# A change to a kernel

A Trainium2 kernel in raw Bass. Each change is traced through the code before it is run; then its result is given, and at the end why.

## The inputs

From the reference program:

~~~python
D_MODEL = 1024
BATCH = 1
SEQ = 256
DEPTH = 2
DEC_BATCH = 8
DEC_SEQ = 4
PAST_LEN = 1024
PAGE_SIZE = 128
HEAD_DIM = 64
MIX_W = D_MODEL
CONV_CH = MIX_W // 4
CONV_WIDTH = 31
ATTN_GROUPS = ((128, 1), (512, 4), (2048, 16))
HEADS_PER_GROUP = (MIX_W - CONV_CH) // 2 // HEAD_DIM // len(ATTN_GROUPS)
ATTN_HEADS = HEADS_PER_GROUP * len(ATTN_GROUPS)
ATTN_W = ATTN_HEADS * HEAD_DIM
ATTN_SCALE = HEAD_DIM ** -0.5
RWKV_HEADS = (MIX_W - CONV_CH - ATTN_W) // HEAD_DIM
RWKV_W = RWKV_HEADS * HEAD_DIM
LORA_DECAY = 64
LORA_AAA = 64
LORA_GATE = 128
LNX_EPS = 64e-5
ROPE_THETA = 10000.0
MEM_TOKENS = 256
XATTN_HEADS = 4
XATTN_HEAD_DIM = D_MODEL // XATTN_HEADS
D_FF = 2816
NORM_EPS = 1e-6
A_COLS = 2 * CONV_CH
B_COLS = 3 * ATTN_W
C_COLS = 3 * RWKV_W + LORA_DECAY + LORA_AAA + LORA_GATE
IN_COLS = A_COLS + B_COLS + C_COLS
F32 = jnp.float32
kernel_name = 'hymba_conv_dilated_rwkv7_macaron_step'
~~~

The reference program's inputs, by name, type and shape:

~~~text
x_prompt: float32 [1, 256, 1024]
x_sample: float32 [8, 4, 1024]
cache_conv: float32 [2, 8, 30, 256]
cache_win1_k: float32 [2, 8, 128, 2, 64]
cache_win1_v: float32 [2, 8, 128, 2, 64]
cache_win2_k: float32 [2, 8, 512, 2, 64]
cache_win2_v: float32 [2, 8, 512, 2, 64]
cache_win3_k: float32 [2, 8, 1024, 2, 64]
cache_win3_v: float32 [2, 8, 1024, 2, 64]
state_shift: float32 [2, 8, 1408]
state_wkv: float32 [2, 8, 6, 64, 64]
cache_mem_k: float32 [2, 8, 256, 4, 256]
cache_mem_v: float32 [2, 8, 256, 4, 256]
mem_prompt: float32 [1, 256, 1024]
ffn1_norm: float32 [2, 1024]
ffn1_w_gate: float32 [2, 1024, 2816]
ffn1_w_up: float32 [2, 1024, 2816]
ffn1_w_down: float32 [2, 2816, 1024]
mix_norm: float32 [2, 1024]
w_in: float32 [2, 1024, 3072]
w_out: float32 [2, 1024, 1024]
conv_w: float32 [2, 31, 256]
conv_b: float32 [2, 256]
conv_ln_g: float32 [2, 256]
conv_ln_b: float32 [2, 256]
rwkv_shift_mix: float32 [2, 1408]
rwkv_w0: float32 [2, 384]
rwkv_w_up: float32 [2, 64, 384]
rwkv_a0: float32 [2, 384]
rwkv_a_up: float32 [2, 64, 384]
rwkv_g_up: float32 [2, 128, 384]
rwkv_k_k: float32 [2, 384]
rwkv_k_a: float32 [2, 384]
rwkv_r_k: float32 [2, 6, 64]
rwkv_lnx_g: float32 [2, 384]
rwkv_lnx_b: float32 [2, 384]
xattn_norm: float32 [2, 1024]
mem_norm: float32 [2, 1024]
xattn_w_q: float32 [2, 1024, 1024]
xattn_w_kv: float32 [2, 1024, 2048]
xattn_w_o: float32 [2, 1024, 1024]
ffn2_norm: float32 [2, 1024]
ffn2_w_gate: float32 [2, 1024, 2816]
ffn2_w_up: float32 [2, 1024, 2816]
ffn2_w_down: float32 [2, 2816, 1024]
final_norm: float32 [1024]
~~~

## The kernel

This version passes the check below. Parts that the changes do not touch are left out, as marked.

~~~python
from contextlib import ExitStack
import numpy as np
import concourse.bass as bass
from concourse import mybir
F32 = mybir.dt.float32
F32R = mybir.dt.float32r
ALU = mybir.AluOpType
ACT = mybir.ActivationFunctionType
AX_X = mybir.AxisListType.X
P = 128
DEPTH, D_MODEL, D_FF = 2, 1024, 2816
TP, DEC_BATCH, DEC_SEQ = 256, 8, 4
TS = DEC_BATCH * DEC_SEQ
T = TP + TS
PAST_LEN = 1024
MEM = 256
KT = D_MODEL // P
FT = D_FF // P
HD = 64
# ... lines 20 to 22 left out
G = len(GROUPS)
CACHED = tuple(min(w, PAST_LEN) for w, _ in GROUPS)
ATTN_SCALE, X_SCALE = HD ** -0.5, 256 ** -0.5
NORM_EPS, CONV_EPS, LNX_EPS = 1e-6, 1e-5, 64e-5
# ... lines 27 to 33 stand in the diff
IN_CUT = (18, 20)
C_LO, C_G, C_K, C_R, C_V = 0, 1, 2, 5, 8
NC_TILES = 11
IN_TILES = 24
# ... lines 38 to 71 left out
for _name, _n in (("ffn1", 8), ("mix", 8), ("xattn", 8), ("mem", 8), ("ffn2", 8), ("final", 8), ("conv_w", 2 * TAPS),
                  ("conv_b", 2), ("conv_g", 2), ("conv_beta", 2), ("shift", NC_TILES), ("w0", J), ("a0", J),
                  ("k_k", J), ("k_a", J), ("r_k", J), ("lnx_g", J), ("lnx_b", J), ("state_shift", NC_TILES * 8),
                  ("lora", 2 * J * P)):
    PAR[_name] = NPAR
# ... lines 77 to 83 stand in the diff
def constants():
    c = np.zeros((P, NCON), np.float32)
    def put(name, a, rows=P):
        a = np.asarray(a, np.float32).reshape(rows, -1)
        c[:rows, CON[name]:CON[name] + a.shape[1]] = a
    i = np.arange(P)
    put("ident", np.eye(P))
    put("ones", np.ones((P, P)))
    put("heads", i[:, None] // HD == i[None] // HD)
    turn = np.zeros((P, P))
    for m in range(P):
        turn[m + 32 if m % HD < 32 else m - 32, m] = -1.0 if m % HD < 32 else 1.0
    put("turn", turn)
    half = HD // 2
    inv = np.power(np.float32(10000.0), -np.arange(half, dtype=np.float32) / np.float32(half)).astype(np.float32)
    pos = np.concatenate([np.arange(TP), np.tile(PAST_LEN + np.arange(DEC_SEQ), DEC_BATCH)]).astype(np.float32)
    ang = (inv[i % half][:, None] * pos[None]).astype(np.float32)
    put("cos", np.cos(ang))
    put("sin", np.sin(ang))
    mask = np.full((P, 2, G, TP), NEG)
    for qt in range(2):
        q = qt * P + i[:, None]
        k = np.arange(TP)[None]
        for g, (win, dil) in enumerate(GROUPS):
            mask[:, qt, g][(q >= k) & (q - k <= win) & ((q - k) % dil == 0)] = 0
    put("mask", mask)
# ... lines 110 to 116 left out
            ms[b, :, t, 0, P + DEC_SEQ * b:P + DEC_SEQ * b + t + 1] = 0
            ms[b, :, t, 1:, P + DEC_SEQ * b + t] = 0
    put("mask_s", ms.reshape(4, 2, 8, -1).transpose(1, 0, 2, 3), rows=64)
# ... lines 120 to 127 stand in the diff
    small = [level(1), level(2), level(1).T, same & (t < s), same & (t <= s), same & (t <= s)]
    put("s_masks", np.concatenate([m[:TS, :TS] for m in small], 1), rows=TS)
    put("s_batch", i[:TS, None] // DEC_SEQ == np.arange(DEC_BATCH)[None], rows=TS)
# ... lines 131 to 133 left out
    put("scan", keep)
    return c
class Line:
    def __init__(self, sem, known):
        self.sem, self.n, self.at, self.last = sem, 0, {}, None
        self.known, self.total = known if known else ({}, 1)
    def done(self, ins, name=None):
        if ins is not self.last:
            self.n += 1
            ins.then_inc(self.sem, 1)
            self.last = ins
        if name is not None:
            assert self.at.setdefault(name, self.n) == self.n, name
        return ins
    def begin_layer(self):
        self.n = 0
    def per_layer(self):
        return max((c for name, c in self.at.items() if name[0] != "final"), default=0)
    def value(self, l, name):
        return l * self.total + (self.total + (self.known.get(name, 1) if self.known else 1))
# ... lines 154 to 157 left out
def program(nc, x_in, mem_in, stream, small, consts, conv_hist, wkv_in, copies, outs, known=None):
    (y_out, conv_out, kv_out, shift_out, wkv_p_out, wkv_s_out, memk_out, memv_out) = outs
    known = known or {}
    with ExitStack() as ctx:
        def sb(name, shape):
# ... lines 163 to 169 stand in the diff
            return nc.alloc_sbuf_tensor_at(name, shape, F32R, offset=offset)
        h_mem = sb("h_mem", [P, 2, KT, T])
        h_at = nc.sbuf_base - 2 * KT * T * 4
        h, h_free = h_mem[:, 0], h_mem[:, 1]
        h_lo, h_hi = split_at("h_lo", [P, KT, T], h_at), split_at("h_hi", [P, KT, T], h_at + KT * T * 4)
        w_hi = ctx.enter_context(nc.sbuf_tensor("w_hi", [P, NW, UNIT], F32R))
        w_lo = ctx.enter_context(nc.sbuf_tensor("w_lo", [P, NW, UNIT], F32R))
# ... lines 177 to 179 left out
        halves = sb("halves", [P, 2 * J])[:]
# ... lines 181 to 184 left out
        def c(name, n, rows=P, at=0):
            return con[0:rows, CON[name] + at:CON[name] + at + n]
        ident, ones, heads = c("ident", P), c("ones", P), c("heads", P)
        top = [0]
        def take(*dims):
            n = int(np.prod(dims))
            v = arena[:, top[0]:top[0] + n]
            top[0] += n
            assert top[0] <= ARENA, top[0]
            if len(dims) == 1:
                return v
            names = "abcd"[:len(dims)]
            return v.rearrange(f"p ({' '.join(names)}) -> p {' '.join(names)}",
                               **{k: d for k, d in zip(names[1:], dims[1:])})
# ... lines 199 to 228 left out
        xs = take(NC_TILES, T)
# ... lines 230 to 233 left out
        a_p, b_p, k_p, r_p = (take(J, T) for _ in range(4))
        gz, oT = (take(J, T) for _ in range(2))
        bon = h_free[:, 0:J, :]
        turned = h_free[:, J, :]
# ... lines 238 to 244 left out
        ld, cl, w_c, w_p, w_i = (take(J, T) for _ in range(5))
        aa, kk = (take(J, T) for _ in range(2))
        k2 = xs[:, C_K:C_K + J, :]
# ... lines 248 to 261 stand in the diff
        usel, vsel = take(DEC_BATCH, P), take(DEC_BATCH, P)
        sm = take(2, 6, J * TS)
        sy = take(2, J * TS)
# ... lines 265 to 270 left out
        vtok = tok[:, 0:2, :].rearrange("p c (g d) -> p c g d", g=G)
        vtok_s = tok[:, 2, :].rearrange("p (g d) -> p g d", g=G)
        sp_ = take(2, G * TP)
        spT = take(2, G, 2, P)
        qbd = h_free[:, J + 1, 0:G * 64].rearrange("p (g c) -> p g c", g=G)
# ... lines 276 to 290 left out
        tensor_done, vector_done, scalar_done = sem("tensor_done"), sem("vector_done"), sem("scalar_done")
# ... lines 292 to 301 left out
        TL, VL, SL, PL = (Line(s, known.get(n)) for s, n in ((tensor_done, "t"), (vector_done, "v"), (scalar_done, "s"),
                                                             (pool_done, "p")))
        store_known = known.get("stores", {})
        stores = {}
        block = ctx.enter_context(nc.Block())
        @block.sync
        def _(sp):
# ... lines 309 to 314 left out
            for l in range(DEPTH):
                for n in range(NSLAB):
                    held = n - NSLOT if n >= NSLOT else n + NSLOT * (ROUNDS - (n >= REST))
                    line, name = (VL, ("lo", UNIT_OF_SLAB[held] + 1)) if held in UNIT_OF_SLAB else (TL, ("slab", held))
# ... lines 319 to 323 left out
                    if n % 5 == 4 and n // 5 < len(copies):
                        src, dst = copies[n // 5]
                        sp.dma_start(dst[l], src[l]).then_inc(copied, 16)
            sp.wait_ge(copied, 16 * 6 * DEPTH)
        @block.gpsimd
        def _(pool):
            n_stores = [0]
            def store(dst, src, name):
                pool.dma_start(dst, src).then_inc(stored, 16)
# ... lines 333 to 419 left out
        def _(pe):
# ... lines 421 to 423 left out
            for l in range(DEPTH):
                TL.begin_layer()
                free = [None] * 8
                def claim(b, released_by):
                    if free[b] is not None:
                        pe.wait_ge(*reached(l, *free[b]))
                    free[b] = released_by
# ... lines 431 to 433 left out
                def split(u, k):
                    pe.wait_ge(vector_done, VL.value(l, ("lo", u)))
# ... lines 436 to 449 left out
                def ffn(tag):
# ... lines 451 to 465 left out
                    for q in range(2 * FT):
# ... lines 467 to 472 left out
                        for d in range(4):
# ... lines 474 to 476 left out
                            s_ = slice(d * P, (d + 1) * P)
                            i = mm3(bank[b][:, 0:T], (hi[:, q % 2, s_], lo_[:, q % 2, s_]), (hid_hi[:, t, :], hid_lo[:, t, :]),
# ... lines 479 to 483 left out
                def columns(tag, first, tiles, src, src_name, banks, reader):
                    for t in tiles:
                        b = banks[t % len(banks)]
                        claim(b, reader(t))
                        hi, lo_ = split(first + t, KT)
                        for k in range(KT):
                            if t == 0:
                                pe.wait_ge(*reached(l, *src_name(k)))
                            i = mm3(bank[b][:, 0:src[0].shape[2]], (hi[:, k, :], lo_[:, k, :]), (src[0][:, k, :], src[1][:, k, :]),
# ... lines 493 to 508 left out
                for kind, rows, off, src in ((0, slice(0, 64), 0, tmp[0:64, 0, :]), (1, slice(64, P), 0, xs[64:P, C_LO, :]),
                                             (2, slice(0, P), J * P, xs[:, C_G, :])):
                    for j in range(J):
                        b = (kind * J + j) % 7
                        claim(b, (SL, ("lora", kind, j)))
                        i = mm(bank[b][:, 0:T], lora[rows, off + j * P:off + (j + 1) * P], src, start=True, stop=True)
# ... lines 515 to 521 left out
                for j in range(J):
                    claim(3 + j, (SL, ("bonus", j)))
                    pe.wait_ge(vector_done, VL.value(l, ("rkr", J - 1)))
                    TL.done(mm(bank[3 + j][:, 0:T], heads, oT[:, j, :], start=True, stop=True), ("bonus", j))
                def vt(j, ct):
                    return xs[:, C_V + j, ct * P:(ct + 1) * P] if ct < 2 else xs[:, C_V + j, TP:T]
                def tile(a, j, ct):
                    return a[:, j, ct * P:(ct + 1) * P] if ct < 2 else a[:, j, TP:T]
                def hh_rows(a, hh):
                    return a[hh * HD:(hh + 1) * HD]
                pair_of = ((a_p, b_p), (b_p, a_p), (k_p, a_p), (b_p, r_p), (k_p, r_p))
                def pair(ct, kind, banks):
                    for hh in range(2):
                        claim(banks[hh], (VL, ("pair", ct, kind, hh)))
                    for j in range(J):
                        for hh in range(2):
                            i = mm(bank[banks[hh]][:, j * P:(j + 1) * P], hh_rows(tile(pair_of[kind][0], j, ct), hh),
                                   hh_rows(tile(pair_of[kind][1], j, ct), hh), start=True, stop=True)
                            if j == J - 1:
                                TL.done(i, ("pair", ct, kind, hh))
                def token_rows(ct, kind, b):
                    claim(b, (SL, ("tok", ct, kind)))
                    for j in range(J):
# ... lines 545 to 578 stand in the diff
                    pe.wait_ge(vector_done, VL.value(l, ("pair", ct, 2, 1)))
                    if ct:
                        pe.wait_ge(vector_done, VL.value(l, ("state", 0)))
                    for j in range(J):
                        o = bank[6][:, j * P:(j + 1) * P]
                        if ct:
# ... lines 585 to 601 stand in the diff
                    claim(5, (VL, ("state", ct)))
                    pe.wait_ge(scalar_done, SL.value(l, ("u", ct)))
                    pe.wait_ge(scalar_done, SL.value(l, ("tok", ct, 1)))
                    pe.wait_ge(vector_done, VL.value(l, ("pair", ct, 4, 1)))
                    for j in range(J):
                        o = bank[4][:, j * P:(j + 1) * P]
                        if ct:
                            mm(o, st[:, j * P:(j + 1) * P], tile(r_p, j, ct), start=True, stop=False, skip_group_check=True)
                        for n in range(2):
# ... lines 611 to 621 stand in the diff
                    claim(b, (VL, ("rope", i6)))
                    pe.wait_ge(scalar_done, SL.value(l, ("in", 15 + i6)))
                    i = mm(bank[b][:, 0:T], c("turn", P), qkv[:, i6, :], start=True, stop=True)
                    TL.done(i, ("turn", i6))
# ... lines 626 to 633 stand in the diff
                    if m == 0:
                        pe.wait_ge(vector_done, VL.value(l, "k_and_r"))
                    if m < 3:
# ... lines 637 to 653 stand in the diff
                    turn(i6)
                solved(1)
                for i6 in range(3, 2 * G):
# ... lines 657 to 660 left out
                for kind, (lhs, rhs) in enumerate(((a_p, b_p), (b_p, a_p), (k_p, a_p), (b_p, r_p), (k_p, r_p))):
                    for j in range(J):
                        o = (kind * J + j) * TS
                        for hh in range(2):
                            i = mm(bank[hh][0:TS, o:o + TS], hh_rows(tile(lhs, j, 2), hh), hh_rows(tile(rhs, j, 2), hh),
# ... lines 666 to 668 left out
                for kind, src in enumerate((b_p, k_p, None)):
                    claim(2 + kind, (SL, ("tok", 2, kind)))
                    for j in range(J):
                        s_ = vt(j, 2) if src is None else tile(src, j, 2)
                        i = nc.tensor.transpose(bank[2 + kind][0:TS, j * P:(j + 1) * P], s_, ident)
                    TL.done(i, ("tok", 2, kind))
                claim(5, (SL, "s_r0"))
                pe.wait_ge(wkv_landed, 16 * l + 16)
                for j in range(J):
                    for b_ in range(DEC_BATCH):
                        col = TP + b_ * DEC_SEQ
                        for hh in range(2):
                            i = mm(bank[5][hh * HD:(hh + 1) * HD, j * TS + b_ * DEC_SEQ:j * TS + (b_ + 1) * DEC_SEQ],
                                   hh_rows(wkv_s[:, j, b_], hh), hh_rows(a_p[:, j, col:col + DEC_SEQ], hh), start=True, stop=True)
# ... lines 683 to 687 left out
                for hh in range(2):
                    for j in range(J):
                        s_ = slice(j * TS, (j + 1) * TS)
                        i = mm(bank[0][0:TS, (hh * J + j) * TS:(hh * J + j + 1) * TS], sm[0:TS, hh, 1, s_], sm[0:TS, hh, 2, s_],
# ... lines 692 to 694 left out
                for hh in range(2):
                    for j in range(J):
                        s_ = slice(j * TS, (j + 1) * TS)
                        i = mm(bank[1][0:TS, (hh * J + j) * TS:(hh * J + j + 1) * TS], sm[0:TS, hh, 0, s_], sy[0:TS, hh, s_],
# ... lines 699 to 702 left out
                pe.wait_ge(scalar_done, SL.value(l, ("tok", 2, 2)))
                for j in range(J):
                    o = bank[6][0:TS, j * P:(j + 1) * P]
                    mm(o, tmp_s[:, j * TS:(j + 1) * TS], ident, start=True, stop=False, skip_group_check=True)
                    for hh in range(2):
                        i = mm(o[:, hh * HD:(hh + 1) * HD], sm[0:TS, hh, 3, j * TS:(j + 1) * TS],
                               tok2[0:TS, 2, j * P + hh * HD:j * P + (hh + 1) * HD], start=False, stop=True,
# ... lines 710 to 714 left out
                for j in range(J):
                    for hh in range(2):
                        s_ = slice(j * P + hh * HD, j * P + (hh + 1) * HD)
                        i = mm(bank[7][0:TS, s_], sm[0:TS, hh, 2, j * TS:(j + 1) * TS], rm2[0:TS, s_], start=True, stop=True)
# ... lines 719 to 721 left out
                for j in range(J):
                    for n in range(2):
                        for hh in range(2):
                            s_ = slice(j * P + hh * HD, j * P + (hh + 1) * HD)
                            oo = bank[4][hh * HD:(hh + 1) * HD, j * TS:(j + 1) * TS]
# ... lines 727 to 735 left out
                def next_states(j):
# ... lines 737 to 739 left out
                    for n, sel_ in enumerate((usel, vsel)):
                        for hh in range(2):
                            o, s_ = bank[b][hh * HD:(hh + 1) * HD, :], slice(j * P + hh * HD, j * P + (hh + 1) * HD)
# ... lines 743 to 774 left out
                def scores(u):
                    hh, qt = divmod(u, 2)
                    n = (qt + 1) * P
                    r_ = slice(hh * HD, (hh + 1) * HD)
# ... lines 779 to 911 left out
                for n in range(4):
                    for mt in range(2):
                        claim(V_BANKS[n * 2 + mt], (SL, ("vx", n * 2 + mt)))
                    for half in range(2):
                        u = kv_unit(KT + 2 * n + half)
                        hi, lo_ = split(u, KT // 2)
                        for mt in range(2):
                            for k4 in range(KT // 2):
                                k, s_ = half * (KT // 2) + k4, slice(mt * P, (mt + 1) * P)
# ... lines 921 to 978 left out
        def _(act):
# ... lines 980 to 982 left out
            for l in range(DEPTH):
                SL.begin_layer()
                def copy(out, in_, name=None):
                    return SL.done(nc.scalar.copy(out, in_), name)
# ... lines 987 to 1036 left out
                def project(t):
# ... lines 1038 to 1045 left out
                    elif t in (12, 14):
# ... lines 1047 to 1053 left out
                SL.done(fn(tmp[:, 1, :], xs[:, C_G, :], ACT.Tanh, scale=0.5), "g_tanh")
                SL.done(fn(tmp[0:64, 0, :], xs[0:64, C_LO, :], ACT.Tanh), "lo_tanh")
                for t in range(IN_CUT[0] - 2, IN_CUT[0]):
                    project(t)
                act.wait_ge(vector_done, VL.value(l, "halves"))
                for kind in range(3):
                    for j in range(J):
# ... lines 1061 to 1064 left out
                        else:
                            SL.done(fn((ld, aa)[kind][:, j, :], bank[b][:, 0:T], ACT.Tanh, scale=0.5,
                                       bias=halves[:, kind * J + j:kind * J + j + 1]), ("lora", kind, j))
# ... lines 1068 to 1083 left out
                for j in range(J):
                    act.wait_ge(tensor_done, TL.value(l, ("bonus", j)))
                    copy(bon[:, j, :], bank[3 + j][:, 0:T], ("bonus", j))
                act.wait_ge(vector_done, VL.value(l, "primed"))
# ... lines 1088 to 1114 stand in the diff
                act.wait_ge(tensor_done, TL.value(l, "s_r0"))
                copy(tmp_s, bank[5][:, 0:J * TS], "s_r0")
                act.wait_ge(tensor_done, TL.value(l, "s_y"))
# ... lines 1118 to 1123 left out
                copy(oT[:, :, TP:T], bank[4][:, 0:J * TS].rearrange("p (j t) -> p j t", j=J), ("o", 2))
# ... lines 1125 to 1127 left out
                SL.done(fn(tmp_ln, oT, ACT.Square), "ln_sq")
                act.wait_ge(tensor_done, TL.value(l, ("conv", "var")))
                SL.done(fn(yc2[:, 0, :], bank[7][:, 0:T], ACT.Sqrt, bias=CONV_EPS, scale=1.0 / 256), "conv_std")
                for j in range(J):
                    act.wait_ge(tensor_done, TL.value(l, ("ln_var", j)))
                    SL.done(fn(tmp_ln[:, j, :], bank[(3, 5, 6)[j]][:, 0:T], ACT.Sqrt, bias=LNX_EPS, scale=1.0 / HD), ("ln_var", j))
# ... lines 1134 to 1150 left out
                for u in range(5):
                    if u < 4:
                        probs(u)
                    if u:
# ... lines 1155 to 1164 left out
                        r_ = slice(hh * HD, (hh + 1) * HD)
                        copy(h[r_, 2:2 + G, qt * P:(qt + 1) * P], bank[6 + hh][r_, 0:G * P].rearrange("p (g c) -> p g c", g=G),
# ... lines 1167 to 1189 left out
                for hh in range(2):
                    r_ = slice(hh * HD, (hh + 1) * HD)
# ... lines 1192 to 1219 left out
                def xexp(u):
                    src = bank[u // 2][:, (u % 2) * MEM:(u % 2 + 1) * MEM] if u < 8 else bank[u - 4][:, 0:MEM]
# ... lines 1222 to 1238 left out
                def sample_probs_T():
                    act.wait_ge(vector_done, VL.value(l, "pz_clear"))
                    act.wait_ge(tensor_done, TL.value(l, ("xpT", 8)))
                    for kt in range(2):
                        src = bank[6][:, kt * P:(kt + 1) * P].rearrange("p (h b t) -> p h b t", h=4, b=DEC_BATCH)
# ... lines 1244 to 1271 left out
        def _(dve):
# ... lines 1273 to 1276 left out
            cp = nc.vector.tensor_copy
            for l in range(DEPTH):
                VL.begin_layer()
                def settle():
                    dve.wait_ge(vector_done, VL.so_far(l))
# ... lines 1282 to 1345 left out
                for ch in range(2):
# ... lines 1347 to 1349 left out
                    settle()
# ... lines 1351 to 1359 left out
                D(ts(xs[:, C_G, :], tmp[:, 1, :], 0.5, 0.5, ALU.mult, ALU.add), "lo_gate")
                for j in range(J):
                    D(ts(kk[:, j, :], xs[:, C_K + j, :], pr("k_k", j), None, ALU.mult), "kk" if j == J - 1 else None)
# ... lines 1363 to 1366 left out
                D(ts(ld, ld, -HALF_DECAY, -HALF_DECAY, ALU.mult, ALU.add))
                settle()
                fl = lambda a: a.rearrange("p j t -> p (j t)")
                D(nc.vector.tensor_tensor_scan(fl(cl), c("scan", J * T), fl(ld), 0.0, ALU.mult, ALU.add))
                settle()
                for ct in range(2):
                    D(cp(mids[:, :, ct:ct + 1], cl[:, :, ct * P + 63:ct * P + 64]))
                settle()
# ... lines 1375 to 1378 left out
                settle()
# ... lines 1380 to 1384 left out
                D(ts(aa, aa, 0.5, 0.5, ALU.mult, ALU.add))
                settle()
                for j in range(J):
                    D(ts(a_p[:, j, :], aa[:, j, :], -1.0, pr("k_a", j), ALU.add, ALU.mult))
                settle()
                D(stt(k2, a_p, 1.0, k2, ALU.add, ALU.mult))
                settle()
                for j in range(J):
                    D(stt(oT[:, j, :], xs[:, C_R + j, :], pr("r_k", j), k2[:, j, :], ALU.mult, ALU.mult), ("rkr", j))
# ... lines 1394 to 1397 left out
                settle()
                D(nc.vector.reciprocal(tmp, tmp))
                settle()
                D(tt(kk, kk, tmp, ALU.mult))
                settle()
# ... lines 1403 to 1405 left out
                settle()
                D(tt(b_p, b_p, w_i, ALU.mult), "primed")
                D(tt(k_p, k2, w_i, ALU.mult))
                D(tt(r_p, xs[:, C_R:C_R + J, :], w_c, ALU.mult), "k_and_r")
                dve.wait_ge(scalar_done, SL.value(l, "w_mid"))
                D(tt(wend[:, :, 0:1], w_c[:, :, P - 1:P], wmid1, ALU.mult))
                D(cp(wend[:, :, 1:2], w_c[:, :, TP - 1:TP]))
                D(cp(wend[:, :, 2:], w_c[:, :, TP + DEC_SEQ - 1:T:DEC_SEQ]))
                settle()
                def b3(mask, n=J):
                    return mask.unsqueeze(1).to_broadcast([mask.shape[0], n, mask.shape[1]])
                def j3(a):
                    return a.rearrange("p (j s) -> p j s", j=J)
                def pair(ct, kind, banks):
# ... lines 1420 to 1446 stand in the diff
                        D(tt(st, st, bank[5][:, 0:J * P], ALU.add))
                        settle()
                    for j in range(J):
                        s_ = slice(j * P, (j + 1) * P)
                        D(stt(st[:, s_], st[:, s_] if ct else bank[5][:, s_], wend[:, j, ct:ct + 1], heads, ALU.mult, ALU.mult),
                          ("state", ct) if j == J - 1 else None)
                def rope(i6):
                    dve.wait_ge(tensor_done, TL.value(l, ("turn", i6)))
                    D(tt(turned, bank[2 + i6 % 2][:, 0:T], c("sin", T), ALU.mult), ("rope", i6))
                    D(tt(qkv[:, i6, :], qkv[:, i6, :], c("cos", T), ALU.mult))
                    settle()
# ... lines 1458 to 1470 stand in the diff
                    level(0, m)
                    if m < 3:
                        pair(0, 2 + m, (2, 3))
                    if m < len(LEVELS) - 1:
                        low_blocks(1, m + 1)
                    level(1, m)
                pair(1, 2, (2, 3))
                state(0)
                pair(1, 3, (2, 3))
                pair(1, 4, (0, 1))
# ... lines 1481 to 1483 left out
                def own(g, hh):
                    return qkv[hh * HD:(hh + 1) * HD, g, TP:T].rearrange("p (d e t) -> p e d t", e=2, t=DEC_SEQ)
                def query_rows():
# ... lines 1487 to 1489 left out
                    settle()
                    q6 = qbd.rearrange("p g (e d h t) -> p g e d h t", e=2, d=4, h=2)
                    for hh in range(2):
                        r_ = slice(hh * HD, (hh + 1) * HD)
                        for g in range(G):
                            D(cp(q6[r_, g, :, :, hh], own(g, hh)))
                        D(cp(q_own[r_, :, :, 4 * hh:4 * hh + 4], own(0, hh)))
                        D(cp(q_own[r_, :, :, 32 + 4 * hh:32 + 4 * hh + 100:33], own(1, hh)))
                        for t2 in range(2):
                            o = 160 + 4 * hh + 34 * t2
                            D(cp(q_own[r_, :, :, o:o + 2], own(2, hh)[:, :, :, 2 * t2:2 * t2 + 2]),
                              "q_rows" if (hh, t2) == (1, 1) else None)
                sm_mask = c("s_masks", 6 * TS, rows=TS).rearrange("p (k s) -> p k s", k=6)
                i32 = ident[0:TS, 0:TS]
                for hh in range(2):
# ... lines 1505 to 1507 left out
                    D(tt(so[:, 0], pv[:, 0], b3(sm_mask[:, 0]), ALU.mult))
                    D(tt(so[:, 1], pv[:, 0], b3(sm_mask[:, 1]), ALU.mult))
                    D(tt(so[:, 2:6], pv[:, 1:5], sm_mask[:, 2:6].unsqueeze(2).to_broadcast([TS, 4, J, TS]), ALU.mult), ("s_pair", hh))
                    settle()
                    D(tt(so[:, 0], so[:, 0], b3(i32), ALU.add))
                    D(tt(so[:, 2], so[:, 2], b3(i32), ALU.add), ("s_masked", hh))
                settle()
                dve.wait_ge(tensor_done, TL.value(l, "s_xinc"))
                D(tt(sm[0:TS, :, 2], sm[0:TS, :, 2], bank[1][0:TS, 0:2 * J * TS].rearrange("p (h c) -> p h c", h=2), ALU.add), "s_x")
                sel = c("s_batch", DEC_BATCH, rows=TS).unsqueeze(2).to_broadcast([TS, DEC_BATCH, P])
                def select(j):
                    s_ = slice(j * P, (j + 1) * P)
                    if j:
                        dve.wait_ge(tensor_done, TL.value(l, ("s_state", j - 1)))
                    D(tt(vsel[0:TS], b3(tok2[0:TS, 2, s_], DEC_BATCH), sel, ALU.mult))
                    dve.wait_ge(scalar_done, SL.value(l, ("u", 2)))
                    D(tt(usel[0:TS], b3(um2[0:TS, s_], DEC_BATCH), sel, ALU.mult), ("s_sel", j))
                def next_states(j):
                    dve.wait_ge(tensor_done, TL.value(l, ("s_state", j)))
                    w = wkv_s[:, j]
                    D(tt(w, w, bank[j][:, :].rearrange("p (b v) -> p b v", b=DEC_BATCH), ALU.add), ("s_state", j))
                    settle()
                    D(tt(w, w, wend[:, j, 2:].unsqueeze(2).to_broadcast([P, DEC_BATCH, HD]), ALU.mult), "wkv_s" if j == J - 1 else None)
                dve.wait_ge(scalar_done, SL.value(l, ("tok", 2, 2)))
# ... lines 1532 to 1534 left out
                for ch in range(2):
                    D(stt(ycv[:, ch, :], bank[7][:, 0:T], -1.0 / 256, ycv[:, ch, :], ALU.mult, ALU.add),
                      "conv_mean" if ch else None)
                for j in range(J):
                    dve.wait_ge(tensor_done, TL.value(l, ("ln_mu", j)))
                    D(stt(oT[:, j, :], bank[(3, 5, 6)[j]][:, 0:T], -1.0 / HD, oT[:, j, :], ALU.mult, ALU.add), ("ln_mu", j))
# ... lines 1541 to 1570 left out
                mask = c("mask", 2 * G * TP).rearrange("p (q g k) -> p q g k", q=2, g=G)
# ... lines 1572 to 1639 left out
                def row_max(hd):
                    src, u = two_units(hd)
                    dve.wait_ge(tensor_done, TL.value(l, ("xs", u.stop - 1)))
# ... lines 1643 to 1645 left out
                def weigh(hd):
                    src, u = two_units(hd)
# ... lines 1648 to 1653 left out
                dve.wait_ge(tensor_done, TL.value(l, ("xs", 7)))
# ... lines 1655 to 1689 left out
def pack_ffn(i, l, tag):
    gate, up = (i[tag + n][l].reshape(D_MODEL, FT, P) for n in ("_w_gate", "_w_up"))
    both = pack_columns(np.stack([gate, up], 2).reshape(D_MODEL, 2 * D_FF))
# ... lines 1693 to 1716 left out
    return np.stack([parts[name][n] for name, n in ORDER])
# ... lines 1718 to 1729 left out
def tokens(xp, xs_):
    both = np.concatenate([xp.reshape(TP, D_MODEL), xs_.reshape(TS, D_MODEL)], 0)
# ... lines 1732 to 1753 left out
def build(nc, arrays, known):
# ... lines 1755 to 1757 left out
    for g in (1, 2, 3):
        for n in "kv":
            size = (CACHED[g - 1] - DEC_SEQ) * P
            dst = nc.dram_tensor(f"out_win{g}{n}", (DEPTH, DEC_BATCH, size), F32, kind="ExternalOutput").ap()
# ... lines 1762 to 1792 left out
    return tuple(np.ascontiguousarray(a) for a in out)
# ... lines 1794 to 1802 left out
~~~

## The check

Each version is built for the chip and then run in the instruction-level simulator with its race detector on. The run must end, and the outputs must be finite and agree with the reference within bounds. A version can fail by a data race, a semaphore race, a deadlock, NaN or inf, wrong values, a read of memory that it has not written, or a refusal by the build. The simulator fills memory that was never written with NaN and refuses most reads of bytes that still belong to an earlier tile. The race detector takes semaphore waits and drains, with what follows from them, as order. Queue order serves between TensorE's matmuls and transposes, except in the row-tile case below; on another engine it does not order a compute instruction's write after an earlier compute instruction's read, whatever the distance. It also counts as data races, when nothing orders them, two engines on one PSUM bank and 32-partition quadrant, reads included; two matmuls from different row tiles of one tiling mode into one bank and quadrant; and two Pool instructions in which different Q7 cores both read or both write the same 16 partitions, the cores being counted from each operand's start partition. A wait on an engine's compute instruction covers its earlier compute instructions. Most reads of SBUF or PSUM bytes last written under another tensor's name are refused, padding included.

## Change 1, to the kernel above

~~~diff
--- before.py
+++ after.py
@@ -27,7 +27,8 @@
 HALF_DECAY = 0.5 * float(np.exp(-0.5))
 NEG = -1e30
 J = 3
-LEVELS = (2, 4, 8, 16, 32, 64)
+LEVELS = (2, 4, 8, 16, 32)
+HC = 2 * J * HD
 CHUNKS = 7 * 32 + 8
 K_BANKS = (1, 2, 3, 6, 0, 7)
 V_BANKS = (6, 7, 6, 7, 0, 1, 2, 3)
@@ -77,7 +78,7 @@
     NPAR += _n
 CON, NCON = {}, 0
 for _name, _n in (("ident", P), ("ones", P), ("heads", P), ("turn", P), ("cos", T), ("sin", T), ("mask", 2 * G * TP),
-                  ("mask_s", G * (P + TS)), ("level1", 2 * P), ("levels", len(LEVELS) * P), ("strict", P), ("upper", P),
+                  ("mask_s", G * (P + TS)), ("ident64", HD), ("level1", 2 * HD), ("levels", len(LEVELS) * HD), ("strict", P), ("upper", P),
                   ("s_masks", 6 * TS), ("s_batch", DEC_BATCH), ("scan", J * T)):
     CON[_name] = NCON
     NCON += _n
@@ -120,8 +121,11 @@
     t, s = i[:, None], i[None]
     def level(m):
         return (t // (2 * m) == s // (2 * m)) & (t % (2 * m) >= m) & (s % (2 * m) < m)
-    put("level1", np.concatenate([level(1), level(1).T], 1))
-    put("levels", np.concatenate([level(m) for m in LEVELS], 1))
+    def blocks(a):
+        return np.where(i[:, None] < HD, a[:, 0:HD], a[:, HD:P])
+    put("ident64", blocks(np.eye(P)))
+    put("level1", np.concatenate([blocks(level(1)), blocks(level(1).T)], 1))
+    put("levels", np.concatenate([blocks(level(m)) for m in LEVELS], 1))
     put("strict", (t < s))
     put("upper", (t <= s))
     same = (t // DEC_SEQ == s // DEC_SEQ)
@@ -163,7 +167,8 @@
             return ctx.enter_context(nc.sbuf_tensor(name, shape, F32))
         def sem(name):
             return ctx.enter_context(nc.semaphore(name))
-        bank = [ctx.enter_context(nc.psum_tensor(f"bank{i}", [P, 512], F32)) for i in range(8)]
+        banks8 = ctx.enter_context(nc.psum_tensor("bank", [P, 8, 512], F32))
+        bank = [banks8[:, i, :] for i in range(8)]
         slots = sb("slots", [P, NSLOT, SLAB])
         x = sb("x", [P, KT, T])
         def split_at(name, shape, offset):
@@ -248,14 +253,14 @@
         top[0] = base2
         tmp = take(J, T)
         top[0] = base2
-        lab0, tm0, xm0, lo0, ym0, lak, lrb, lrk = (take(2, J * P) for _ in range(8))
+        blocks0 = [take(HC) for _ in range(6)]
+        xfull = [take(2 * J, P) for _ in range(2)]
+        lak, lrb, lrk = (take(2, J * P) for _ in range(3))
         rm, um, st = (take(J * P) for _ in range(3))
         tok = take(3, J * P)
-        pairs_of = [a.rearrange("p (h c) -> p h c", h=2) for a in
-                    (xs[:, 0:8, :].rearrange("p c t -> p (c t)")[:, i * 2 * J * P:(i + 1) * 2 * J * P] for i in range(3))]
-        ym1 = h_free[:, J + 1:, :].rearrange("p c t -> p (c t)")[:, 0:2 * J * P].rearrange("p (h c) -> p h c", h=2)
-        lab, tm, xm = ([a, b] for a, b in zip((lab0, tm0, xm0), pairs_of))
-        lo, ym = [lo0, tok[:, 0:2, :]], [ym0, ym1]
+        blocks1 = [xs[:, 0:8, :].rearrange("p c t -> p (c t)")[:, i * HC:(i + 1) * HC] for i in range(6)]
+        lab, tm, xm, lo, ym, corner = zip(blocks0, blocks1)
+        toks = [tok, h_free[:, J + 1:, :].rearrange("p c t -> p (c t)").rearrange("p (k c) -> p k c", k=3)]
         wkv_s = take(J, DEC_BATCH, HD)
         ycv, prod = take(2, T), take(2, 2, T)
         top[0] = base2
@@ -545,34 +550,50 @@
                         s_ = vt(j, ct) if kind == 2 else tile((b_p, k_p)[kind], j, ct)
                         i = nc.tensor.transpose(bank[b][:, j * P:(j + 1) * P], s_, ident)
                     TL.done(i, ("tok", ct, kind))
+                def diag_pair(ct, kind, banks):
+                    for hh in range(2):
+                        claim(banks[hh], (VL, ("diag", ct, 1)) if kind else (SL, ("lab", ct)))
+                    for j in range(J):
+                        lhs, rhs = (tile(a, j, ct) for a in pair_of[kind])
+                        for e in range(2):
+                            for hh in range(2):
+                                own = slice(e * HD, (e + 1) * HD)
+                                if kind == 0 and e == 1:
+                                    o = bank[banks[hh]][own, 0:HC].rearrange("p (o c) -> p o c", o=2)[:, :, j * HD:(j + 1) * HD]
+                                    r = hh_rows(rhs, hh).rearrange("p (o c) -> p o c", o=2)
+                                else:
+                                    o = bank[banks[hh]][own, (J + j) * HD:(J + j + 1) * HD]
+                                    r = hh_rows(rhs, hh)[:, own]
+                                i = mm(o, hh_rows(lhs, hh)[:, own], r, start=True, stop=True)
+                    TL.done(i, ("diag", ct, kind))
+                def block_products(b, lhs, rhs, halves):
+                    for h6 in range(2 * J):
+                        s_ = slice(h6 * HD, (h6 + 1) * HD)
+                        for r_, o_ in halves:
+                            i = mm(bank[b][o_, s_], lhs[r_, s_], rhs[r_, s_], start=True, stop=True)
+                    return i
+                top_, low_ = slice(0, HD), slice(HD, P)
+                both = ((top_, top_), (low_, low_))
                 def level_y(ct, m):
-                    for hh in range(2):
-                        b = 4 * ct + hh
-                        claim(b, (SL, ("y", ct, m, hh)))
-                        pe.wait_ge(vector_done, VL.value(l, ("lo", ct, m)))
-                        pe.wait_ge(vector_done, VL.value(l, ("x", ct, m - 1, hh) if m else ("x0", ct, hh)))
-                        for j in range(J):
-                            s_ = slice(j * P, (j + 1) * P)
-                            i = mm(bank[b][:, s_], lo[ct][:, hh, s_], xm[ct][:, hh, s_], start=True, stop=True)
-                        TL.done(i, ("y", ct, m, hh))
+                    claim(4 * ct, (SL, ("y", ct, m)))
+                    if m < len(LEVELS):
+                        pe.wait_ge(vector_done, VL.value(l, ("lo", ct, m) if m else ("diag", ct, 0)))
+                    pe.wait_ge(vector_done, VL.value(l, ("x", ct, m - 1) if m else ("x0", ct)))
+                    if m < len(LEVELS):
+                        i = block_products(4 * ct, lo[ct], xm[ct], both)
+                    else:
+                        i = block_products(4 * ct, corner[ct], xm[ct], ((low_, top_),))
+                    TL.done(i, ("y", ct, m))
                 def level_inc(ct, m):
-                    for hh in range(2):
-                        b = 4 * ct + 2 + hh
-                        claim(b, (VL, ("x", ct, m, hh)))
-                        pe.wait_ge(scalar_done, SL.value(l, ("y", ct, m, hh)))
-                        pe.wait_ge(vector_done, VL.value(l, ("t", ct, m - 1, hh) if m else ("t0", ct, hh)))
-                        for j in range(J):
-                            s_ = slice(j * P, (j + 1) * P)
-                            i = mm(bank[b][:, s_], tm[ct][:, hh, s_], ym[ct][:, hh, s_], start=True, stop=True)
-                        TL.done(i, ("xinc", ct, m, hh))
-                        if m == len(LEVELS) - 1:
-                            continue
-                        b = 4 * ct + hh
-                        claim(b, (VL, ("t", ct, m, hh)))
-                        for j in range(J):
-                            s_ = slice(j * P, (j + 1) * P)
-                            i = mm(bank[b][:, s_], ym[ct][:, hh, s_], tm[ct][:, hh, s_], start=True, stop=True)
-                        TL.done(i, ("tinc", ct, m, hh))
+                    last = m == len(LEVELS)
+                    claim(4 * ct + 1, (SL, ("xfull", ct)) if last else (VL, ("x", ct, m)))
+                    pe.wait_ge(scalar_done, SL.value(l, ("y", ct, m)))
+                    pe.wait_ge(vector_done, VL.value(l, ("t", ct, m - 1) if m else ("t0", ct)))
+                    TL.done(block_products(4 * ct + 1, tm[ct], ym[ct], both[:1] if last else both), ("xinc", ct, m))
+                    if last:
+                        return
+                    claim(6 + ct, (VL, ("t", ct, m)))
+                    TL.done(block_products(6 + ct, ym[ct], tm[ct], both[:1] if m == len(LEVELS) - 1 else both), ("tinc", ct, m))
                 def right_sides(ct):
                     claim(6, (SL, ("r", ct)))
                     pe.wait_ge(scalar_done, SL.value(l, ("tok", ct, 2)))
@@ -585,17 +606,17 @@
                             mm(o, tile(a_p, j, ct), st[:, j * P:(j + 1) * P], start=True, stop=False, skip_group_check=True)
                         for hh in range(2):
                             i = mm(o[:, hh * HD:(hh + 1) * HD], lak[:, hh, j * P:(j + 1) * P],
-                                   tok[:, 2, j * P + hh * HD:j * P + (hh + 1) * HD], start=ct == 0, stop=True,
+                                   toks[ct][:, 2, j * P + hh * HD:j * P + (hh + 1) * HD], start=ct == 0, stop=True,
                                    skip_group_check=True)
                     TL.done(i, ("r", ct))
                 def solved(ct):
                     claim(7, (SL, ("u", ct)))
                     pe.wait_ge(scalar_done, SL.value(l, ("r", ct)))
-                    pe.wait_ge(vector_done, VL.value(l, ("x", ct, len(LEVELS) - 1, 1)))
+                    pe.wait_ge(scalar_done, SL.value(l, ("xfull", ct)))
                     for j in range(J):
                         for hh in range(2):
                             s_ = slice(j * P + hh * HD, j * P + (hh + 1) * HD)
-                            i = mm(bank[7][:, s_], xm[ct][:, hh, j * P:(j + 1) * P], rm[:, s_], start=True, stop=True)
+                            i = mm(bank[7][:, s_], xfull[ct][:, hh * J + j, :], rm[:, s_], start=True, stop=True)
                     TL.done(i, ("u", ct))
                 def outputs_and_state(ct):
                     claim(4, (SL, ("o", ct)))
@@ -611,11 +632,11 @@
                             for hh in range(2):
                                 s_ = slice(j * P + hh * HD, j * P + (hh + 1) * HD)
                                 oo = bank[4][hh * HD:(hh + 1) * HD, j * P:(j + 1) * P]
-                                mm(oo, tok[:, 2, s_] if n else um[:, s_], (lrk if n else lrb)[:, hh, j * P:(j + 1) * P],
+                                mm(oo, toks[ct][:, 2, s_] if n else um[:, s_], (lrk if n else lrb)[:, hh, j * P:(j + 1) * P],
                                    start=ct == 0 and n == 0, stop=n == 1, skip_group_check=True)
                         s_ = slice(j * P, (j + 1) * P)
-                        mm(bank[5][:, s_], tok[:, 0, s_], um[:, s_], start=True, stop=False)
-                        i = mm(bank[5][:, s_], tok[:, 1, s_], tok[:, 2, s_], start=False, stop=True)
+                        mm(bank[5][:, s_], toks[ct][:, 0, s_], um[:, s_], start=True, stop=False)
+                        i = mm(bank[5][:, s_], toks[ct][:, 1, s_], toks[ct][:, 2, s_], start=False, stop=True)
                     TL.done(i, ("o_state", ct))
                 def turn(i6):
                     b = 2 + i6 % 2
@@ -626,8 +647,8 @@
                 pe.wait_ge(vector_done, VL.value(l, "primed"))
                 for ct in range(2):
                     for kind in range(2):
-                        pair(ct, kind, (4 * ct + 2 * kind, 4 * ct + 2 * kind + 1))
-                for m in range(len(LEVELS)):
+                        diag_pair(ct, kind, (4 * ct + 2 - 2 * kind, 4 * ct + 3 - 2 * kind))
+                for m in range(len(LEVELS) + 1):
                     level_y(0, m)
                     level_y(1, m)
                     level_inc(0, m)
@@ -637,17 +658,19 @@
                         pair(0, 2 + m, (2, 3))
                     elif m == 3:
                         token_rows(0, 2, 2)
+                        token_rows(0, 0, 3)
+                    elif m == 4:
+                        token_rows(0, 1, 2)
+                    else:
+                        right_sides(0)
                     level_inc(1, m)
-                token_rows(0, 0, 0)
-                token_rows(0, 1, 1)
-                right_sides(0)
+                solved(0)
+                token_rows(1, 2, 0)
                 pair(1, 2, (2, 3))
-                solved(0)
                 outputs_and_state(0)
-                token_rows(1, 2, 0)
+                token_rows(1, 0, 7)
                 pair(1, 3, (2, 3))
                 pair(1, 4, (0, 1))
-                token_rows(1, 0, 7)
                 token_rows(1, 1, 2)
                 right_sides(1)
                 for i6 in range(3):
@@ -1088,27 +1111,59 @@
                 act.dma_start(wkv_s, wkv_in[l]).then_inc(wkv_landed, 16)
                 def token_rows(ct, kind, b):
                     act.wait_ge(tensor_done, TL.value(l, ("tok", ct, kind)))
-                    copy(tok[:, kind], bank[b][:, 0:J * P], ("tok", ct, kind))
+                    copy(toks[ct][:, kind], bank[b][:, 0:J * P], ("tok", ct, kind))
+                for ct in range(2):
+                    b = 4 * ct + 2
+                    act.wait_ge(vector_done, VL.value(l, ("diag", ct, 0)))
+                    copy(lab[ct].rearrange("p (h c) -> p h c", h=2), banks8[:, b:b + 2, HC // 2:HC])
+                    copy(corner[ct][HD:P].rearrange("p (h c) -> p h c", h=2), banks8[HD:P, b:b + 2, 0:HC // 2], ("lab", ct))
+                def level_y(ct, m):
+                    r_ = slice(0, P) if m < len(LEVELS) else slice(0, HD)
+                    act.wait_ge(tensor_done, TL.value(l, ("y", ct, m)))
+                    copy(ym[ct][r_], bank[4 * ct][r_, 0:HC], ("y", ct, m))
+                def heads6(a):
+                    return a.rearrange("p (h c) -> p h c", h=2 * J)
+                def own_blocks(ct):
+                    act.wait_ge(vector_done, VL.value(l, ("x", ct, len(LEVELS) - 1)))
+                    for e in range(2):
+                        own = slice(e * HD, (e + 1) * HD)
+                        copy(xfull[ct][own, :, own], heads6(xm[ct])[own])
+                def last_block(ct):
+                    act.wait_ge(tensor_done, TL.value(l, ("xinc", ct, len(LEVELS))))
+                    copy(xfull[ct][0:HD, :, HD:P], heads6(bank[4 * ct + 1][0:HD, 0:HC]), ("xfull", ct))
+                def right_sides(ct):
+                    act.wait_ge(tensor_done, TL.value(l, ("r", ct)))
+                    copy(rm, bank[6][:, 0:J * P], ("r", ct))
+                def solved(ct):
+                    act.wait_ge(tensor_done, TL.value(l, ("u", ct)))
+                    copy(um, bank[7][:, 0:J * P], ("u", ct))
+                def outputs(ct):
+                    act.wait_ge(tensor_done, TL.value(l, ("o_state", ct)))
+                    copy(oT[:, :, ct * P:(ct + 1) * P], bank[4][:, 0:J * P].rearrange("p (j t) -> p j t", j=J), ("o", ct))
                 for m in range(len(LEVELS)):
-                    for ct in range(2):
-                        for hh in range(2):
-                            act.wait_ge(tensor_done, TL.value(l, ("y", ct, m, hh)))
-                            copy(ym[ct][:, hh], bank[4 * ct + hh][:, 0:J * P], ("y", ct, m, hh))
+                    level_y(0, m)
+                    level_y(1, m)
                     if m == 3:
                         token_rows(0, 2, 2)
-                token_rows(0, 0, 0)
-                token_rows(0, 1, 1)
-                for ct in range(2):
-                    if ct:
-                        token_rows(1, 2, 0)
-                        token_rows(1, 0, 7)
-                        token_rows(1, 1, 2)
-                    act.wait_ge(tensor_done, TL.value(l, ("r", ct)))
-                    copy(rm, bank[6][:, 0:J * P], ("r", ct))
-                    act.wait_ge(tensor_done, TL.value(l, ("u", ct)))
-                    copy(um, bank[7][:, 0:J * P], ("u", ct))
-                    act.wait_ge(tensor_done, TL.value(l, ("o_state", ct)))
-                    copy(oT[:, :, ct * P:(ct + 1) * P], bank[4][:, 0:J * P].rearrange("p (j t) -> p j t", j=J), ("o", ct))
+                        token_rows(0, 0, 3)
+                    elif m == 4:
+                        token_rows(0, 1, 2)
+                level_y(0, len(LEVELS))
+                act.wait_ge(vector_done, VL.value(l, "zeroed"))
+                own_blocks(0)
+                level_y(1, len(LEVELS))
+                last_block(0)
+                right_sides(0)
+                own_blocks(1)
+                last_block(1)
+                solved(0)
+                token_rows(1, 2, 0)
+                outputs(0)
+                token_rows(1, 0, 7)
+                token_rows(1, 1, 2)
+                right_sides(1)
+                solved(1)
+                outputs(1)
                 for kind in range(3):
                     act.wait_ge(tensor_done, TL.value(l, ("tok", 2, kind)))
                     copy(tok2[0:TS, kind], bank[2 + kind][0:TS, 0:J * P], ("tok", 2, kind))
@@ -1420,27 +1475,37 @@
                     for hh in range(2):
                         src = j3(bank[banks[hh]][:, 0:J * P])
                         dve.wait_ge(tensor_done, TL.value(l, ("pair", ct, kind, hh)))
-                        if kind == 0:
-                            D(cp(lab[ct][:, hh], bank[banks[hh]][:, 0:J * P]))
-                            D(tt(j3(tm[ct][:, hh]), src, b3(c("level1", P)), ALU.mult), ("pair", ct, kind, hh))
-                        elif kind == 1:
-                            D(tt(j3(xm[ct][:, hh]), src, b3(c("level1", P, at=P)), ALU.mult), ("pair", ct, kind, hh))
-                        else:
-                            D(tt(j3((lak, lrb, lrk)[kind - 2][:, hh]), src, b3(c("strict" if kind == 2 else "upper", P)), ALU.mult),
-                              ("pair", ct, kind, hh))
+                        D(tt(j3((lak, lrb, lrk)[kind - 2][:, hh]), src, b3(c("strict" if kind == 2 else "upper", P)), ALU.mult),
+                          ("pair", ct, kind, hh))
+                def h6(a):
+                    return a.rearrange("p (h s) -> p h s", h=2 * J)
+                def own_blocks(b):
+                    return banks8[:, b:b + 2, HC // 2:HC].rearrange("p h (j s) -> p h j s", j=J)
+                def hj(a):
+                    return a.rearrange("p (h j s) -> p h j s", h=2, j=J)
+                def every_head(mask):
+                    return mask.unsqueeze(1).unsqueeze(1).to_broadcast([P, 2, J, HD])
+                def first_level(ct):
+                    b = 4 * ct
+                    dve.wait_ge(tensor_done, TL.value(l, ("diag", ct, 0)))
+                    D(tt(hj(tm[ct]), own_blocks(b + 2), every_head(c("level1", HD)), ALU.mult))
+                    D(tt(hj(lo[ct]), own_blocks(b + 2), every_head(c("levels", HD)), ALU.mult), ("diag", ct, 0))
+                    dve.wait_ge(tensor_done, TL.value(l, ("diag", ct, 1)))
+                    D(tt(hj(xm[ct]), own_blocks(b), every_head(c("level1", HD, at=HD)), ALU.mult), ("diag", ct, 1))
+                    settle()
+                    D(tt(h6(xm[ct]), h6(xm[ct]), b3(c("ident64", HD), 2 * J), ALU.add), ("x0", ct))
+                    D(tt(h6(tm[ct]), h6(tm[ct]), b3(c("ident64", HD), 2 * J), ALU.add), ("t0", ct))
                 def low_blocks(ct, m):
-                    lab6, lo6 = (a[ct].rearrange("p h (j s) -> p (h j) s", j=J) for a in (lab, lo))
-                    if m:
-                        dve.wait_ge(tensor_done, TL.value(l, ("y", ct, m - 1, 1)))
-                    D(tt(lo6, lab6, b3(c("levels", P, at=m * P), 2 * J), ALU.mult), ("lo", ct, m))
+                    if m == 1:
+                        dve.wait_ge(scalar_done, SL.value(l, ("lab", ct)))
+                    dve.wait_ge(tensor_done, TL.value(l, ("y", ct, m - 1)))
+                    D(tt(h6(lo[ct]), h6(lab[ct]), b3(c("levels", HD, at=m * HD), 2 * J), ALU.mult), ("lo", ct, m))
                 def level(ct, m):
-                    for hh in range(2):
-                        dve.wait_ge(tensor_done, TL.value(l, ("xinc", ct, m, hh)))
-                        D(tt(xm[ct][:, hh], xm[ct][:, hh], bank[4 * ct + 2 + hh][:, 0:J * P], ALU.add), ("x", ct, m, hh))
-                    for hh in range(2):
-                        if m < len(LEVELS) - 1:
-                            dve.wait_ge(tensor_done, TL.value(l, ("tinc", ct, m, hh)))
-                            D(tt(tm[ct][:, hh], tm[ct][:, hh], bank[4 * ct + hh][:, 0:J * P], ALU.add), ("t", ct, m, hh))
+                    dve.wait_ge(tensor_done, TL.value(l, ("xinc", ct, m)))
+                    D(tt(xm[ct], xm[ct], bank[4 * ct + 1][:, 0:HC], ALU.add), ("x", ct, m))
+                    r_ = slice(0, HD) if m == len(LEVELS) - 1 else slice(0, P)
+                    dve.wait_ge(tensor_done, TL.value(l, ("tinc", ct, m)))
+                    D(tt(tm[ct][r_], tm[ct][r_], bank[6 + ct][r_, 0:HC], ALU.add), ("t", ct, m))
                 def state(ct):
                     dve.wait_ge(tensor_done, TL.value(l, ("o_state", ct)))
                     if ct:
@@ -1458,13 +1523,9 @@
                     D(tt(qkv[:, i6, :], qkv[:, i6, :], turned, ALU.add), "roped" if i6 == 2 * G - 1 else None)
                     settle()
                 for ct in range(2):
-                    for kind in range(2):
-                        pair(ct, kind, (4 * ct + 2 * kind, 4 * ct + 2 * kind + 1))
-                    settle()
-                    for hh in range(2):
-                        D(tt(j3(tm[ct][:, hh]), j3(tm[ct][:, hh]), b3(ident), ALU.add), ("t0", ct, hh))
-                        D(tt(j3(xm[ct][:, hh]), j3(xm[ct][:, hh]), b3(ident), ALU.add), ("x0", ct, hh))
-                    low_blocks(ct, 0)
+                    first_level(ct)
+                for ct in range(2):
+                    D(nc.vector.memset(xfull[ct][HD:P, :, 0:HD], 0.0), "zeroed" if ct else None)
                 for m in range(len(LEVELS)):
                     if m < len(LEVELS) - 1:
                         low_blocks(0, m + 1)
~~~

### Trace

1. The diff, hunk by hunk.
   - `LEVELS` loses 64 and `HC` = 384 is added.
   - Constants: `ident64` is added, and `level1` and `levels` shrink to 64-wide blocks.
   - PSUM becomes one tensor `banks8` with eight slices.
   - Arena: six 384-wide blocks per chunk, `xfull` twice, and `toks[1]` in `h_free`.
   - PE: `diag_pair`, `block_products`, a new `level_y`/`level_inc`, `solved` reading `xfull`, and a new schedule.
   - ACT: copies of `lab`/`corner`, `own_blocks`, `last_block`, and a new order.
   - DVE: `first_level`, `low_blocks`, `level`, and a memset of `xfull`.

2. Space. Before, eight takes of 768 gave 6144 floats. Now 6×384 + 2×768 + 3×768 = 2304 + 1536 + 2304 = 6144, so `rm`, `tok` and `wkv_s` keep their offsets. `blocks1` needs 6×384 = 2304 = 8×288, exactly `xs[:, 0:8]`. `toks[1]` is 4×288 = 1152 = 3×384. `CON` shrinks.

3. Do the blocks describe the same inverse? `blocks` keeps columns 0:64 for the top rows and 64:128 for the low rows. Levels 1 to 32 finish both 64×64 inverses. The last step forms Y = corner^T · xm over the low rows into the top rows, then tm_top^T · Y. That is the top-right block of the transposed inverse. `solved` uses `xfull` as lhsT, and an upper `xfull` is what the old `xm` was. Head order is hh·J + j in `hj`, in `heads6` and in `xfull[ct][:, hh * J + j, :]`.

4. `diag_pair(0, 0, (2, 3))`, j = 0. For e = 0 it writes rows 0:64, columns 192:256. For e = 1 it writes rows 64:128, columns 0:64 and 192:256, from rhs viewed [64, 2, 64], so counts match. j = 2 ends at columns 192 and 384. DVE reads columns 192:384 on all partitions, and ACT reads 0:192 on rows 64:128 only: all written. Nothing accumulates, so `start=True` clearing bits costs nothing. Reading two banks in one instruction is permitted on trn2, as the Trainium skill's advanced details state.

5. Do row tiles meet in one quadrant? In `diag_pair`, row tile hh goes only to `banks[hh]`. In `block_products`, top rows go to top partitions and low rows to low partitions: different quadrants. Within `block_products` the exception is m = 5, where low rows go to the top of bank 4·ct, last written by the top row tile at m = 4. `claim(4 * ct, ...)` there waits for SL `("y", ct, 4)`, whose copy waited for TL `("y", ct, 4)`. That orders the pair.

6. Banks 2, 3, 6 and 7 have two readers. DVE makes `tm` and `lo`, then signals `("diag", ct, 0)`. ACT waits for it before copying, and ends with `("lab", ct)`. PE claims 2, 3 for `pair(0, 2)` and 6, 7 for `tinc` after that lab. Banks 0, 1, 4 and 5 are released by `("diag", ct, 1)`.

7. Level trips, ct = 0.
   - m = 0: `y` waits for diag (lo) and x0. The increment waits for SL y and t0 and uses banks 1 and 6.
   - DVE `low_blocks(0, 1)` waits for SL lab and TL y(0,0), so `lab` is present and `lo` is free.
   - DVE `level` waits for xinc, then tinc. Its read of its own older `tm` or `xm` is ordered through PE, which waited for t(m−1) and x(m−1).
   - m = 2: ACT overwrites `ym` after TL y(0,2), which follows tinc(0,1) on PE.
   - m = 4: tinc covers only top rows, and DVE adds only `tm[0:64]`. m = 5 reads only the top of `tm`.
   - m = 5: `corner` has no direct wait, but the claim on SL y(0,4) covers the earlier lab copies. Bank 1 is claimed after VL x(0,4).

8. Who writes `xfull`? DVE zeroes rows 64:128, columns 0:64 of both, the second named `"zeroed"`, and ACT waits for it. `own_blocks` fills both diagonal blocks after VL x(ct,4). `last_block` fills rows 0:64, columns 64:128. `solved` waits for SL xfull, which covers all four quarters.

9. Could the new order deadlock?
   - PE at m = 5: y(0), y(1), inc(0), `right_sides(0)`, inc(1), `solved(0)`.
   - ACT: y(0), zeroed, own(0), y(1), last(0), r(0), own(1), last(1), u(0). Every wait is for an item PE or DVE issues without needing a later ACT item.
   - Token rows (0,2), (0,0) at m = 3 and (0,1) at m = 4 match on both sides.
   - Then PE issues tok(1,2), pair(1,2), outputs(0), tok(1,0), pair(1,3), pair(1,4), tok(1,1), r(1). ACT takes tok(1,2), o(0), tok(1,0), tok(1,1), r(1), u(1), o(1). Claims: 0 after SL tok(1,2), 1 after xfull(0), 2 after pair(1,3,0), 4 after y(1,5), 5 after xfull(1), 6 after r(0), 7 after u(0) and then tok(1,0). No cycle appears.

10. Is `xs[:, 0:8]` still read when `blocks1` is written? `r_p` and `k_p` read it on DVE, and `settle()` follows the `wend` copies. DVE writes after that, and ACT writes only after `("diag", 1, 0)`. PE's `vt` reads start at tile 8.

11. `toks[1]` now lives until `outputs_and_state(1)`, and `qbd` overlaps its first 192 columns. `query_rows` is defined after a three-line gap that follows `pair(1, 4)`, and its call is left out. `state(1)` waits for `("o_state", 1)`, which covers PE's reads, but the position of both calls is not printed. Nothing printed places a `qbd` write earlier. `turned` is `h_free[:, 3]`, outside `toks[1]`. ACT's writes to `toks[1]` cover all 1152 columns before PE reads.

12. Do sample buffers overwrite `xfull` or `xm` early? `sm` starts at base2 + 2048 and reaches 3200. DVE's masked writes there follow PE's sample pair products, issued after `solved(1)`, though the exact wait is left out. `usel` and `vsel` come later still, and ACT's read of `xm` precedes SL xfull, which PE awaited.

13. Reuse of `um`, `rm`, `lak` and `lrb` by chunk 1: each write waits for a TL item issued after PE's chunk 0 read. DVE's new adds take one SBUF and one PSUM input, or two SBUF inputs both starting at partition 0. The memset starts at partition 64. All are legal.

14. No fault follows from the printed lines. The riskiest new access is the m = 5 matmul from low rows into top partitions of bank 4·ct, closed by `claim(4 * ct, (SL, ("y", ct, m)))` from the previous level. The lifetime of `toks[1]` against `qbd` leaves a small remainder. The forecast is a pass.

Verdict before the run: it passes the check (chance of passing: 83 in 100).

### Result

The version passed the check. It also gave the right result on a Trainium2 chip.

## Why change 1 passed

A near version failed with a data race:

~~~text
PsumBankConflict: PSUM bank conflict (core 0): DVE READ(bank) and the earlier Activation READ(bank) both use PSUM bank 0, partitions 0-31, and nothing orders them: the earlier instruction is Activation instruction #227 and engine DVE is only synchronized with Activation instructions through #221.
Prior Instruction I-15084 : ACT TensorCopy wait:S[tensor_done]>=487 out=[dt.float32@arena_set+12198:[[23910, 128], [1, 384]]] in=[dt.float32@bank_set+192:[[4096, 128], [512, 2], [1, 192]]]  update:S[scalar_done]++1
[cut]
~~~

From that version to this one:

~~~diff
--- before.py
+++ after.py
@@ -553,5 +553,5 @@
                 def diag_pair(ct, kind, banks):
                     for hh in range(2):
-                        claim(banks[hh], (VL, ("diag", ct, kind)))
+                        claim(banks[hh], (VL, ("diag", ct, 1)) if kind else (SL, ("lab", ct)))
                     for j in range(J):
                         lhs, rhs = (tile(a, j, ct) for a in pair_of[kind])
@@ -577,6 +577,4 @@
                 def level_y(ct, m):
                     claim(4 * ct, (SL, ("y", ct, m)))
-                    if m == 0:
-                        pe.wait_ge(scalar_done, SL.value(l, ("lab", ct)))
                     if m < len(LEVELS):
                         pe.wait_ge(vector_done, VL.value(l, ("lo", ct, m) if m else ("diag", ct, 0)))
@@ -650,5 +648,5 @@
                 for ct in range(2):
                     for kind in range(2):
-                        diag_pair(ct, kind, (4 * ct + 2 * kind, 4 * ct + 2 * kind + 1))
+                        diag_pair(ct, kind, (4 * ct + 2 - 2 * kind, 4 * ct + 3 - 2 * kind))
                 for m in range(len(LEVELS) + 1):
                     level_y(0, m)
@@ -1116,6 +1114,6 @@
                     copy(toks[ct][:, kind], bank[b][:, 0:J * P], ("tok", ct, kind))
                 for ct in range(2):
-                    b = 4 * ct
-                    act.wait_ge(tensor_done, TL.value(l, ("diag", ct, 0)))
+                    b = 4 * ct + 2
+                    act.wait_ge(vector_done, VL.value(l, ("diag", ct, 0)))
                     copy(lab[ct].rearrange("p (h c) -> p h c", h=2), banks8[:, b:b + 2, HC // 2:HC])
                     copy(corner[ct][HD:P].rearrange("p (h c) -> p h c", h=2), banks8[HD:P, b:b + 2, 0:HC // 2], ("lab", ct))
@@ -1491,8 +1489,8 @@
                     b = 4 * ct
                     dve.wait_ge(tensor_done, TL.value(l, ("diag", ct, 0)))
-                    D(tt(hj(tm[ct]), own_blocks(b), every_head(c("level1", HD)), ALU.mult))
-                    D(tt(hj(lo[ct]), own_blocks(b), every_head(c("levels", HD)), ALU.mult), ("diag", ct, 0))
+                    D(tt(hj(tm[ct]), own_blocks(b + 2), every_head(c("level1", HD)), ALU.mult))
+                    D(tt(hj(lo[ct]), own_blocks(b + 2), every_head(c("levels", HD)), ALU.mult), ("diag", ct, 0))
                     dve.wait_ge(tensor_done, TL.value(l, ("diag", ct, 1)))
-                    D(tt(hj(xm[ct]), own_blocks(b + 2), every_head(c("level1", HD, at=HD)), ALU.mult), ("diag", ct, 1))
+                    D(tt(hj(xm[ct]), own_blocks(b), every_head(c("level1", HD, at=HD)), ALU.mult), ("diag", ct, 1))
                     settle()
                     D(tt(h6(xm[ct]), h6(xm[ct]), b3(c("ident64", HD), 2 * J), ALU.add), ("x0", ct))
~~~

The easiest place to break was `banks8[:, b:b + 2, HC // 2:HC]`. DVE reads it for `tm` and `lo`, and ACT reads it for `lab`.

In the near version both engines waited only for TL `("diag", ct, 0)`, so nothing ordered them. The message names the ACT copy: PSUM offset 192, two banks at step 512, 192 columns each. That is the `lab` copy with `b = 4 * ct = 0`. The other party is a DVE read of bank 0, likely one of the two `own_blocks(b)` multiplies. DVE was synchronized with ACT only through #221, and the copy is #227.

The passing version has `act.wait_ge(vector_done, VL.value(l, ("diag", ct, 0)))`. That name is on the `lo` multiply, and the wait also covers the earlier `tm` multiply. Kind 0 now uses banks 2, 3 (6, 7), released to PE by `(SL, ("lab", ct))`. Banks 0, 1 (4, 5) hold kind 1, which DVE alone reads, so `level_y` no longer needs its own wait for `lab`.

The deciding rule is that two engines on one bank and quadrant need an order, reads included. The message and the Trainium skill's PSUM page both give it; that page measured ScalarE-read with VectorE-read collisions on trn2. The near version on a chip: not run.

The trace in hindsight. Step 6 decided it: it names the two readers, the VL wait that orders them and the `lab` release. Step 14 ranked the m = 5 row-tile change as riskier; that access is real and its claim holds. Recounted: 6144 floats on both sides, 2304 = 8×288, 1152 = 3×384, `sm` from 2048 to 3200. 

Step 11 rested on the unprinted places of the `query_rows` and `state(1)` calls, and step 12 on an unprinted wait. The simulator pass settles both doubts for the checker. The right chip result agrees, but does not by itself prove an order there.

To carry over. When a change adds a second engine that reads a PSUM bank, check for a wait between the two readers, not only each reader's wait on the matmul, and check that the bank's next claim waits for the last reader.
